# A change to a kernel

A Trainium2 kernel in Tile. Each change is traced through the code before it is run; then its result is given, and at the end why.

## The inputs

From the reference program:

~~~python
D_MODEL = 2048
BATCH = 1
SEQ = 256
DEPTH = 2
GRID_W = 64
CTX_LEN = 256
N_MIXERS = 4
ROPE_BASE = 10000.0
EPS = 1e-6
NEG_INF = -1e30
BLOCK = 128
HEAD_DIM = 128
SWA_HEADS = D_MODEL // HEAD_DIM
SWA_KV_HEADS = SWA_HEADS // 4
SWA_WINDOW = BLOCK
SWA_WIDTH = SWA_HEADS * HEAD_DIM
SWA_IN = SWA_WIDTH + 2 * SWA_KV_HEADS * HEAD_DIM + SWA_WIDTH
MLA_HEADS = D_MODEL // HEAD_DIM
MLA_Q_RANK = 512
MLA_KV_RANK = 256
MLA_NOPE = 128
MLA_ROPE = 64
MLA_V = 128
MLA_WIDTH = MLA_HEADS * MLA_V
MLA_IN = MLA_Q_RANK + MLA_KV_RANK + MLA_ROPE + MLA_WIDTH
HYENA_WIDTH = D_MODEL
HYENA_ORDER = 2
HYENA_BANDS = 16
HYENA_EMB = 1 + 2 * HYENA_BANDS
HYENA_HIDDEN = 64
HYENA_CONV = 3
HYENA_DECAY_TARGET = 1e-2
HYENA_FAST_DECAY = 0.3
HYENA_SLOW_DECAY = 1.5
HYENA_IN = (HYENA_ORDER + 1) * HYENA_WIDTH + HYENA_WIDTH
DIFF_HEADS = D_MODEL // (2 * HEAD_DIM)
DIFF_WIDTH = DIFF_HEADS * 2 * HEAD_DIM
DIFF_IN = 4 * DIFF_WIDTH
~~~

The reference program's inputs, by name, type and shape:

~~~text
x: float32 [1, 256, 2048]
c: float32 [1, 2048]
ctx: float32 [1, 256, 2048]
c_ctx: float32 [2048]
norm_g: float32 [2, 2048]
ada_w: float32 [2, 2048, 6144]
ada_b: float32 [2, 6144]
swa_w_in: float32 [1, 2048, 5120]
swa_q_g: float32 [1, 128]
swa_k_g: float32 [1, 128]
swa_sink: float32 [1, 16]
swa_w_out: float32 [1, 2048, 2048]
mla_w_in: float32 [1, 2048, 2880]
mla_qa_g: float32 [1, 512]
mla_kva_g: float32 [1, 256]
mla_w_qb: float32 [1, 512, 3072]
mla_w_kvb: float32 [1, 256, 4096]
mla_qn_nope_g: float32 [1, 128]
mla_qn_pe_g: float32 [1, 64]
mla_kn_nope_g: float32 [1, 128]
mla_kn_pe_g: float32 [1, 64]
mla_w_out: float32 [1, 2048, 2048]
hyena_w_in: float32 [0, 2048, 8192]
hyena_conv_w: float32 [0, 3, 6144]
hyena_conv_b: float32 [0, 6144]
hyena_f_w1: float32 [0, 33, 64]
hyena_f_b1: float32 [0, 64]
hyena_f_w2: float32 [0, 64, 64]
hyena_f_b2: float32 [0, 64]
hyena_f_freq: float32 [0, 2, 64]
hyena_f_w3: float32 [0, 64, 8192]
hyena_skip: float32 [0, 2, 2048]
hyena_w_out: float32 [0, 2048, 2048]
diff_w_in: float32 [0, 2048, 8192]
diff_q_g: float32 [0, 128]
diff_k_g: float32 [0, 128]
diff_lq1: float32 [0, 128]
diff_lk1: float32 [0, 128]
diff_lq2: float32 [0, 128]
diff_lk2: float32 [0, 128]
diff_subln_g: float32 [0, 256]
diff_w_out: float32 [0, 2048, 2048]
~~~

## The kernel

This version passes the check below. Parts that the changes do not touch are left out, as marked.

~~~python
# ... lines 1 to 3 stand in the diff
import concourse.bass as bass
import concourse.tile as tile
from concourse import mybir
from concourse.bass_utils import run_bass_kernel_spmd
from concourse._compat import with_exitstack
F32 = mybir.dt.float32
F32R = mybir.dt.float32r
BF16 = mybir.dt.bfloat16
AF = mybir.ActivationFunctionType
ALU = mybir.AluOpType
AX = mybir.AxisListType.X
PSUM = bass.MemoryType.PSUM
P = 128
KT = 16
D = 2048
NX = 256
# ... lines 20 to 25 left out
POOL = 0.0
# ... lines 27 to 34 left out
LAT_TQ = 2.061
FRAC = [0.32, 0.64, 0.82, 1.0]
G1, G1CUT = 0.9, 29
XONLY = 9
WB = 3
# ... lines 40 to 45 stand in the diff
def _win_pieces():
    out = []
    for k0, nk in GROUPS:
        for c in range(6):
            for u in range(0, nk, 2):
                out.append((k0 + u, min(2, nk - u), c))
# ... lines 52 to 74 stand in the diff
    def small(n, tag):
        return sp.tile([P, n], F32, tag=tag, name=nm(tag), bufs=6)
    def mmps():
        return pm.tile([P, 512], F32, tag="mm", name=nm("mm"))
    def tpps():
        return ps_.tile([P, 512], F32, tag="s", name=nm("tp"))
    def sps():
        return ps_.tile([P, 512], F32, tag="s", name=nm("s"))
    def htile(dt=F32R):
        return hp.tile([P, 512], dt, tag="h", name=nm("h"))
    def atile(dt=F32):
        return ap_.tile([P, 512], dt, tag="acc", name=nm("acc"))
    def ktile(dt=F32R):
        return bp.tile([P, 512], dt, tag="k", name=nm("k"))
    def qtile(dt=F32R):
        return bp.tile([P, 512], dt, tag="q", name=nm("q"), bufs=4)
    def ntile(dt=F32):
        return sp.tile([P, 256], dt, tag="kn", name=nm("kn"), bufs=3)
    def f(t):
        return t.bitcast(F32)
    def split(src, hi, lo):
        S.copy(hi, src)
        V.tensor_tensor(lo, src, f(hi), op=ALU.subtract)
    clock = [0.0]
    pend = []
    queue = []
# ... lines 101 to 116 stand in the diff
    def defer(us, fn, key=None):
        pend.append((clock[0] + us, fn, key))
    def run_due():
        while True:
            due = [e for e in pend if e[0] <= clock[0]]
# ... lines 122 to 124 left out
            pend.remove(e)
            e[1]()
    def ensure(key):
        for e in [x for x in pend if x[2] == key]:
            if e in pend:
                pend.remove(e)
                e[1]()
    def flush():
        while pend:
            e = min(pend, key=lambda x: x[0])
            pend.remove(e)
            e[1]()
    def piece(src, n, gen, split_it=True, key=None):
        queue.append(dict(src=src, n=n, gen=gen, split=split_it, key=key))
    def call(fn, key=None):
        queue.append(dict(src=None, gen=fn, key=key))
    def ahead():
        i = head[0]
        wk = {"w": AHEAD_DMA if i >= FIRST else -1, "k": AHEAD_K}
        n = {"w": 0, "k": 0}
        for j in range(i, min(len(queue), i + 40)):
            t = queue[j]
            if t["src"] is None:
                continue
            kind = t.get("kind", "w")
            if "raw" not in t and n[kind] <= wk[kind]:
                if kind == "w":
# ... lines 152 to 158 stand in the diff
            t = queue[j]
            if t["src"] is None or not t["split"]:
                continue
            if n > AHEAD_SPLIT or "raw" not in t:
                break
            if "w" not in t:
                c = t["n"]
                hi = wp.tile([P, 1024], F32R, tag="whi", name=nm("whi"), bufs=2)
                lo = wp.tile([P, 1024], F32R, tag="wlo", name=nm("wlo"), bufs=2)
                S.copy(hi[:, :c], t["raw"][:, :c])
                cut = c - int(c * t.get("pool", POOL)) // 64 * 64
                if cut:
                    V.tensor_tensor(lo[:, :cut], t["raw"][:, :cut], f(hi[:, :cut]), op=ALU.subtract)
                if cut < c:
                    G.tensor_tensor(lo[:, cut:c], t["raw"][:, cut:c], f(hi[:, cut:c]),
                                    op=ALU.subtract)
                t["w"] = (hi, lo)
            n += 1
    def step():
        if cur[0] is None:
            if head[0] >= len(queue):
                return False
            t = queue[head[0]]
            if t.get("wait") and t["wait"] not in done:
# ... lines 183 to 190 left out
            args = t["w"] if t["split"] else (t["raw"],)
# ... lines 192 to 212 left out
    def until(key):
        while key not in done:
            run_due()
            if not step():
                if not pend:
                    raise AssertionError(key)
                e = min(pend, key=lambda x: x[0])
                pend.remove(e)
                e[1]()
    def rsq(dst, src, n, eps):
        V.tensor_scalar(dst, src, eps, None, ALU.add)
        G.tensor_tensor(dst, dst, mhalf[:, :n], op=ALU.pow)
    mhalf = cp.tile([P, 16], F32, tag="mhalf", name="mhalf")
    V.memset(mhalf, -0.5)
    ones = cp.tile([P, P], F32, tag="ones", name="ones")
    V.memset(ones, 1.0)
    cc = const("cc", [P, 2, KT])
    ident = const("ident", [P, P])
    sil = cp.tile([P, KT, 32], F32, tag="sil", name="sil")
    V.memset(sil, 0.0)
    ce = tmp()[:, :2 * KT]
    cev = ce.rearrange("p (v k) -> p v k", v=2)
    S.activation(cev, cc, AF.Exp, scale=-1.0)
    V.tensor_scalar(ce, ce, 1.0, None, ALU.add)
    V.reciprocal(ce, ce)
    V.tensor_tensor(sil[:, :, 0:2], cc.rearrange("p v k -> p k v"),
                    cev.rearrange("p v k -> p k v"), op=ALU.mult)
    xk = {}
# ... lines 241 to 247 stand in the diff
            sq = tmp()
            S.activation(sq, t, AF.Square)
            V.tensor_tensor(ssq[kt % 2], ssq[kt % 2], sq, op=ALU.add)
    V.tensor_tensor(ssq[0], ssq[0], ssq[1], op=ALU.add)
    adab = const("adab", [P, 2, 48])
    normg = const("normg", [P, 2, KT])
    ada = [cp.tile([P, 2, 48], F32, tag=f"ada{i}", name=f"ada{i}") for i in range(2)]
    def ada_finish(ps, layer, cols, m, then):
        sb = tmp()
        V.tensor_copy(sb[:, :m * P], ps[:, :m * P])
        def later():
            tp = tpps()
            if len(cols) == 2:
                for i in range(2):
                    mm(tp[:, :64], sb[:, :P], ident[:, 64 * i:64 * (i + 1)], i == 0, i == 1)
# ... lines 263 to 266 left out
            for j, cs in enumerate(cols):
                i = 0
                while i < len(cs):
                    e = i + 1
                    while e < len(cs) and cs[e] == cs[e - 1] + 1:
                        e += 1
                    c0, n = cs[i], e - i
                    V.tensor_tensor(ada[layer][:, :, c0:c0 + n], tpv[:, 32 * j:32 * j + 2, i:e],
                                    adab[:, layer, c0:c0 + n].unsqueeze(1).to_broadcast([P, 2, n]),
                                    op=ALU.add)
                    i = e
            then()
        return later
    def ada_g(layer, k0, b):
        sl = slice(16 + k0, 16 + k0 + b)
        V.scalar_tensor_tensor(ada[layer][:, :, sl], ada[layer][:, :, sl], 1.0,
# ... lines 283 to 291 stand in the diff
        n = m * P
        off = sum(P * KT * 2 * x[1] * P for x in BATCHES[:bi])
        box = {}
        out = []
        def gen(q):
            def g(w):
                if q == 0:
                    box["ps"] = sps()
                    box["w"] = []
                r = 512 // n
                half = 4 // ng
# ... lines 303 to 311 stand in the diff
        for q in range(npc):
            src = a["ada0"][off + q * P * 512:off + (q + 1) * P * 512].rearrange("(p n) -> p n", p=P)
            out.append(dict(src=src, n=512, gen=gen(q), split=False, key=None, kind="k"))
        def fin():
            cols = []
            for j in range(ng):
                cols.append([k0 + nt if nt < b else 16 + k0 + nt - b
                             for nt in range(j * m, (j + 1) * m)])
            defer(LAT_ADA, ada_finish(box["ps"], 0, cols, m, lambda: ada_g(0, k0, b)), ("ada0", bi))
        out.append(dict(src=None, gen=fin, key=None))
        return out
    def ada_rest_tasks(sec, hf):
        box = {}
        out = []
        def gen(ck):
# ... lines 327 to 334 stand in the diff
            out.append(dict(src=a["ada1"][sec, hf, ck], n=1024, gen=gen(ck), split=False, key=None))
        def fin():
            cols = [[16 * sec + 8 * hf + 2 * j + i for i in range(2)] for j in range(4)]
            then = (lambda: ada_g(1, 8 * hf, 8)) if sec == 1 else (lambda: None)
            defer(LAT_ADA, ada_finish(box["ps"], 1, cols, 2, then), ("ada1", sec))
        out.append(dict(src=None, gen=fin, key=None))
        return out
    gv = {}
    def gate_prepare(layer, nv, alloc):
        gv[layer] = dict(cb=[])
        def one(i):
            def g():
                if i == 0:
                    gv[layer]["acc"] = ntile()[:, :64 * nv].rearrange("p (v n q) -> p v n q", v=nv, n=KT)
# ... lines 349 to 355 stand in the diff
                gv[layer]["cb"].append(t)
            return dict(src=None, gen=g, key=None)
        return [one(i) for i in range(4 * nv)]
    def gate0_tile(i):
# ... lines 360 to 362 left out
        return sp.tile([P, 512], F32, tag=tag, name=nm("cb"), bufs=3 if tag == "p" else 2)
    def gate_ada_tasks(layer, nv):
        out = []
        def gen(n, hf):
            def g(w):
                for q in range(2):
                    for v in range(nv):
# ... lines 370 to 373 left out
                        V.scalar_tensor_tensor(jk, w[:, sl], 0.5, cb, op0=ALU.mult, op1=ALU.mult,
                                               accum_out=gv[layer]["acc"][:, v, n, c0:c0 + 1])
# ... lines 376 to 378 left out
        for n in range(KT):
            for hf in range(2):
                out.append(dict(src=a["adag"][layer, n, hf], n=1024, gen=gen(n, hf), split=False,
# ... lines 382 to 385 left out
                V.tensor_reduce(d[:, v], gv[layer]["acc"][:, v], axis=AX, op=ALU.add)
            V.tensor_tensor(d, d, adab[:, layer, 32:48].unsqueeze(1).to_broadcast([P, nv, KT]),
                            op=ALU.add)
        out.append(dict(src=None, gen=fin, key=("adag", layer)))
# ... lines 390 to 425 left out
        S.activation(dst_hi, t, AF.Identity, bias=ad[:, v, kt:kt + 1])
        V.scalar_tensor_tensor(dst_lo, t, ad[:, v, kt:kt + 1], f(dst_hi),
                               op0=ALU.add, op1=ALU.subtract)
    box = {}
    h = {}
    def make_h0(kt):
        hi, lo = htile(), htile()
        for v in range(2):
            vs = slice(v * NX, (v + 1) * NX)
            norm_mod(hi[:, vs], lo[:, vs], xk[kt][:, vs], box["rb"][:, vs], 0, v, kt)
        h[kt] = (hi, lo)
    acc = {}
    cps = {}
    def qkv_piece(gi, k0, nk, kt0, n, c):
        def g(wh, wl):
            if kt0 == k0:
                cps[c] = [mmps() for _ in range(4)]
# ... lines 443 to 452 left out
    def qkv_evac(gi, c):
        def g():
            for t in range(4):
                if gi == 0:
                    acc[c, t] = atile()
                    S.copy(acc[c, t], cps[c][t])
# ... lines 459 to 466 stand in the diff
            if gi == len(GROUPS) - 1 and 2 <= c:
                swa_q(0, c - 2)
        return g
    def force(bi):
        return dict(src=None, gen=lambda: ensure(("ada0", bi)), key=None)
    gb = cp.tile([P, 384], F32, tag="gb", name="gb")
    gcol = cp.tile([P, 4], F32, tag="gcol", name="gcol")
    sinkb = cp.tile([P, HQ], F32, tag="sinkb", name="sinkb")
    nsink = cp.tile([P, HQ], F32, tag="nsink", name="nsink")
    masks = cp.tile([P, 3, P], BF16, tag="masks", name="masks")
    def rope_table(name, src, g, dim):
        qr = dim // 4
        t = cp.tile([P, 2, 2, dim], F32, tag=name, name=name)
        V.tensor_tensor(t[:, 0], src[:, 0], g.unsqueeze(1).to_broadcast([P, 2, dim]), op=ALU.mult)
# ... lines 481 to 483 left out
            dv = t[:, 1, tt].rearrange("p (b t) -> p b t", b=2)
            V.tensor_tensor(dv[:, :, :qr], sv[:, :, :qr], gv[:, :, qr:], op=ALU.mult)
            V.tensor_tensor(dv[:, :, qr:], sv[:, :, qr:], gv[:, :, :qr], op=ALU.mult)
        return t
# ... lines 488 to 499 stand in the diff
        tabs["k2"] = rope_table("rk_t2", rope2, gb[:, 320:384], 64)
    def rope(dst, scr, src, tab, tt, nh, dim):
        qr = dim // 4
        n = nh * dim
        V.tensor_tensor(dst[:, :n].rearrange("p (h d) -> p h d", h=nh),
                        src.rearrange("p (h d) -> p h d", h=nh),
                        tab[:, 0, tt].unsqueeze(1).to_broadcast([P, nh, dim]), op=ALU.mult)
        s4 = src.rearrange("p (h b t) -> p h b t", h=nh, b=2)
        d4 = scr[:, :n].rearrange("p (h b t) -> p h b t", h=nh, b=2)
        t4 = tab[:, 1, tt].rearrange("p (b t) -> p b t", b=2).unsqueeze(1).to_broadcast([P, nh, 2, 2 * qr])
        V.tensor_tensor(d4[:, :, :, :qr], s4[:, :, :, qr:], t4[:, :, :, :qr], op=ALU.mult)
        V.tensor_tensor(d4[:, :, :, qr:], s4[:, :, :, :qr], t4[:, :, :, qr:], op=ALU.mult)
        V.tensor_tensor(dst[:, :n], dst[:, :n], scr[:, :n], op=ALU.add)
    def sumsq(src, nh, dim, dst, scale):
        scr = tmp()
        for j in range(nh):
            S.activation(scr[:, :dim], src[:, j * dim:(j + 1) * dim], AF.Square, scale=scale,
                         accum_out=dst[:, j:j + 1])
    def pv_t(pa, nk):
        out = []
        for kp in range(nk // 2):
# ... lines 521 to 525 left out
            ph = sp.tile([P, 512], F32R, tag="pth", name=nm("pth"), bufs=2)
            pl = sp.tile([P, 512], F32R, tag="ptl", name=nm("ptl"), bufs=2)
            split(tp, ph, pl)
            out.append((ph, pl))
        return out
    def pv_m(pts, vs, ops):
        nk = 2 * len(pts)
        for kp, (ph, pl) in enumerate(pts):
            for u in range(2):
                kk = 2 * kp + u
                vh, vl = vs(kk)
                sl = slice(u * 256, (u + 1) * 256)
                mm3(ops, vh, vl, ph[:, sl], pl[:, sl], kk == 0, kk == nk - 1)
# ... lines 539 to 545 stand in the diff
        if g % 2 == 0:
            for t in range(4):
                kvacc[t] = acc[0, t] if g == 0 else reload(3, t)
        gs = slice((g % 2) * P, (g % 2 + 1) * P)
        gv = slice(256 + (g % 2) * P, 256 + (g % 2 + 1) * P)
# ... lines 551 to 566 left out
        for t in range(4):
            ts_ = slice(t * P, (t + 1) * P)
            split(kvacc[t][:, gv], vh[:, ts_], vl[:, ts_])
        def later():
# ... lines 571 to 574 left out
            split(tp, kh, kl)
        defer(LAT_PREP, later, ("kv", g))
        kT[g] = (kh, kl)
        vt[g] = (vh, vl)
    def swa_q(p, t):
        g, pr = divmod(p, 2)
        cs = slice(pr * 256, (pr + 1) * 256)
        if g == 0:
# ... lines 583 to 589 stand in the diff
        V.tensor_scalar(rq, ss[:, :2], float(P), EPS * P, ALU.mult, ALU.add)
        G.tensor_tensor(rq, rq, mhalf[:, :2], op=ALU.pow)
        if t < 2:
            src = tmp()
            rope(src, src[:, 256:], q, tabs["q"], t, 2, P)
# ... lines 595 to 597 left out
        def later():
# ... lines 599 to 602 left out
            if t < 2:
                split(tp, qh, ql)
            else:
                S.activation(qh, tp, AF.Copy, scale=gcol[:, 0:1])
# ... lines 607 to 609 left out
    def swa_unit(p, t):
        g, pr = divmod(p, 2)
# ... lines 612 to 656 left out
    def gate_tasks(wsrc, hd, n, dst):
        box = {}
        out = []
        def gen(hf):
            def g(wh, wl):
                if hf == 0:
                    box["ps"] = mmps()
                ps = box["ps"]
                for u in range(8):
                    kt = hf * 8 + u
                    us = slice(u * P, (u + 1) * P)
# ... lines 668 to 679 left out
        out.append(dict(src=None, gen=fin, key=("gate", n, hd)))
# ... lines 681 to 686 left out
    first = ada_first_tasks(0)
# ... lines 688 to 697 left out
    for gi, (k0, nk) in enumerate(GROUPS):
        main = []
        for c in range(6):
            while pi < len(wins) and wins[pi][2] == c and k0 <= wins[pi][0] < k0 + nk:
                kt0, n, _ = wins[pi]
# ... lines 703 to 734 left out
    x1, x1d = {}, {}
    ssq1 = {}
    h1 = [{}, {}]
    def o0_split(v, hd):
        if v == 0:
            o0[hd] = (htile(), htile())
        vs = slice(v * NX, (v + 1) * NX)
        split(sg[hd][:, vs], o0[hd][0][:, vs], o0[hd][1][:, vs])
    def out0_tasks(v0, v1, n, cuts=(0, 8, 16)):
        box = {}
        out = []
        vs = slice(v0 * NX, (v1 + 1) * NX)
        def gen(ka, kb):
            def g(wh, wl):
                if ka == 0:
                    box["ps"] = mmps()
                for kt in range(ka, kb):
                    us = slice((kt - ka) * P, (kt - ka + 1) * P)
                    oh, ol = o0[kt]
                    mm3(box["ps"][:, vs], wh[:, us], wl[:, us], oh[:, vs], ol[:, vs],
                        kt == 0, kt == KT - 1)
# ... lines 756 to 758 left out
        for ka, kb in zip(cuts, cuts[1:]):
            hf, u = divmod(ka, 8)
            out.append(dict(src=a["wout"][n, hf][:, u * P:(u + kb - ka) * P], n=(kb - ka) * P,
                            gen=gen(ka, kb), split=True, key=None, wt=WB if v0 < v1 else 1))
        def fin():
            if v0 == 0:
                x1[n] = atile()
            for v in range(v0, v1 + 1):
                fin_half(n, v, box["ps"][:, v * NX:(v + 1) * NX])
        out.append(dict(src=None, gen=fin, key=("x1", v0, v1, n), wt=0))
        return out
# ... lines 770 to 781 stand in the diff
        else:
            t = tmp()[:, :NX]
            S.activation(t, x1[n][:, vs], AF.Square)
            V.tensor_tensor(ssq1[v][:, :NX], ssq1[v][:, :NX], t, op=ALU.add)
        if n == (KT - 1 if v == 0 or XONLY == 0 else XONLY - 1):
            def mk(rb):
                box["rb", v] = rb
                if v == 1:
                    for kt in range(KT):
                        norm1(1, kt)
            defer(2.0, lambda: rms_bcast(ssq1[v], 2, mk, 3.0), ("h1", v))
    def norm1(v, kt):
        vs = slice(v * NX, (v + 1) * NX)
        hi, lo = [t[:, vs] for t in o0[kt]]
        norm_mod(hi, lo, x1[kt][:, vs], box["rb", v][:, :NX], 1, v, kt)
        h1[v][kt] = (hi, lo)
    out0 = [dict(src=None, gen=lambda: None, key=None, wait="o0a")]
# ... lines 799 to 801 left out
    out0.append(dict(src=None, gen=lambda: None, key=None, wait="o0b"))
# ... lines 803 to 808 left out
    out0.append(dict(src=None, gen=lambda: None, key=None, wait="o0c"))
# ... lines 810 to 821 left out
    for p in range(8):
        for hd in (2 * p, 2 * p + 1):
            until(("gate", NT, hd))
        if p == 7:
            for hd in range(12):
                o0_split(0, hd)
            done.add("o0a")
        t_start = clock[0]
        for t in range(4):
# ... lines 831 to 833 left out
            if p == 7 and t == 2:
                ensure(("t", 7, 1))
                pump(clock[0] + 3.0)
# ... lines 837 to 839 left out
                done.add("o0b")
# ... lines 841 to 846 left out
    flush()
    for hd in range(16):
        o0_split(1, hd)
    done.add("o0c")
# ... lines 851 to 857 stand in the diff
    def mwy_piece(pr):
        def g(wh, wl):
            if pr == 0:
                box["y"] = [mmps() for _ in range(2)]
            for t in range(2):
                for u in range(2):
# ... lines 864 to 867 left out
                    mm3(box["y"][t], hh[:, ts_], hl[:, ts_], wh[:, ws], wl[:, ws],
                        kt == 0, kt == KT - 1)
                    yield
        return g
    def mwx_piece(pr):
        def g(wh, wl):
            if pr == 0:
                box["x"] = [sps() for _ in range(2)] + [mmps() for _ in range(2)]
            for t in range(4):
                for u in range(2):
# ... lines 878 to 881 left out
                    mm3(box["x"][t][:, :320], hh[:, ts_], hl[:, ts_], wh[:, ws], wl[:, ws],
# ... lines 883 to 904 left out
    def lat_x():
# ... lines 906 to 908 left out
        for t in range(4):
# ... lines 910 to 915 left out
            ck = tmp()
# ... lines 917 to 1049 left out
    def mla_unit(p, j):
# ... lines 1051 to 1067 left out
        def vs(kk):
# ... lines 1069 to 1094 left out
    for p in range(8):
# ... lines 1096 to 1104 left out
        kvt = dict(src=a["wkvb"][p], n=1024, gen=kv_task(p), split=True, key=None)
        if p > 1:
            kvt["wait"] = ("adone", p - 2)
        dq.append(kvt)
        if p < 7:
            dq += mla_gate_tasks(p + 1, 0)
        dq.append(dict(src=None, gen=lambda: None, key=("kvq", p)))
    dq += mla_gate_tasks(7, 1)
    queue.extend(dq)
    def out1_tasks(n, cuts=(0, 8, 16)):
        box = {}
        out = []
        def gen(ka, kb):
            def g(wh, wl):
                if ka == 0:
                    box["ps"] = mmps()
                for kt in range(ka, kb):
                    us = slice((kt - ka) * P, (kt - ka + 1) * P)
                    mm3(box["ps"][:, :NX], wh[:, us], wl[:, us], *o1[kt], kt == 0, kt == KT - 1)
                    if kt % 2 == 1:
                        yield
            return g
        for ka, kb in zip(cuts, cuts[1:]):
            hf, u = divmod(ka, 8)
            out.append(dict(src=a["mwo"][n, hf][:, u * P:(u + kb - ka) * P], n=(kb - ka) * P,
# ... lines 1130 to 1140 stand in the diff
    early = [out1_tasks(n, (0, 8, 12, 16)) for n in range(EARLY1)]
    for t in early:
        queue.extend(t[:2])
    queue.append(dict(src=None, gen=lambda: None, key=None, wait="o1"))
    for t in early:
        queue.extend(t[2:])
    for n in range(EARLY1, KT):
        queue.extend(out1_tasks(n))
    def o1_split(p):
        for j in range(2):
            o1[2 * p + j] = halves.pop(0), halves.pop(0)
            split(sg1[p][:, j, :], *o1[2 * p + j])
    ensure(("h1", 0))
    until(("kvq", 0))
    for p in range(8):
        until(("kvq", p))
        until(("gate", NX, 2 * p))
# ... lines 1158 to 1161 left out
        if p == 7:
            until(("gate", NX, 15))
# ... lines 1164 to 1166 left out
            done.add("o1a")
        for j in range(2):
            t_start = clock[0]
            mla_unit(p, j)
            if p < 7 or j == 0:
                pump(t_start + (PER_M if p < 7 else PER_ML))
    flush()
    for p in range(6, 8):
        o1_split(p)
# ... lines 1176 to 1181 stand in the diff
    row = np.repeat(np.arange(rows, dtype=np.float32), 64)
    col = np.tile(np.arange(64, dtype=np.float32), rows)
    half = dim // 2
    inv = (1.0 / (np.float32(10000.0) ** (np.arange(0, half, 2, dtype=np.float32) / np.float32(half)))).astype(np.float32)
    ar = row[:, None] * inv[None, :]
    ac = col[:, None] * inv[None, :]
    ang = np.concatenate([ar, ar, ac, ac], axis=-1).astype(np.float32)
    cos, sin = np.cos(ang), np.sin(ang)
    qr = half // 2
    sgn = np.ones(dim, np.float32)
    sgn[:qr] = -1
    sgn[half:half + qr] = -1
    t = np.stack([cos, sin * sgn]).astype(np.float32)
    return np.ascontiguousarray(t.reshape(2, 2, P, dim).transpose(2, 0, 1, 3))
def _cols(v):
    return np.asarray(v).reshape(-1, P).T
def _layout(i):
    C = np.ascontiguousarray
    o = {}
    o["cc"] = C(np.stack([_cols(i["c"][0]), _cols(i["c_ctx"])], 1))
    o["ident"] = np.eye(P, dtype=np.float32)
    o["adab"] = C(np.stack([_cols(i["ada_b"][0]), _cols(i["ada_b"][1])], 1))
    o["normg"] = C(np.stack([_cols(i["norm_g"][0]), _cols(i["norm_g"][1])], 1))
    xT = np.concatenate([i["x"][0].T, i["ctx"][0].T], 1)
    o["xT"] = C(xT.reshape(KT, P, NT).transpose(1, 0, 2))
    aw = i["ada_w"][0].reshape(KT, P, 48, P)
    parts = []
    for k0, b in BATCHES:
        m, ng, _, npc = _ada_shape(b)
# ... lines 1211 to 1241 left out
    o["wkvb"] = C(kb.reshape(2, P, 8, 512).transpose(2, 1, 0, 3).reshape(8, P, 1024))
    def bc(*vs):
        return C(np.broadcast_to(np.concatenate(vs)[None], (P, sum(len(v) for v in vs))))
    o["gb"] = bc(i["swa_q_g"][0], i["swa_k_g"][0], i["mla_qn_pe_g"][0], i["mla_kn_pe_g"][0])
    o["gb2"] = bc(i["mla_qa_g"][0], i["mla_kva_g"][0], i["mla_qn_nope_g"][0], i["mla_kn_nope_g"][0])
    o["gcol"] = C(np.stack([i["swa_q_g"][0], i["swa_k_g"][0], i["mla_qn_nope_g"][0],
                            i["mla_kn_nope_g"][0]], 1))
    o["sinkb"] = bc(i["swa_sink"][0])
    o["rope1"] = _tables(128)
    o["rope2"] = _tables(64)
    import ml_dtypes
    qi = np.arange(P)[:, None]
    ki = np.arange(P)[None, :]
    neg = np.float32(-1e30)
    mk = np.stack([np.where(ki <= qi, np.float32(0), neg), np.where(ki >= qi, np.float32(0), neg),
                   np.eye(P, dtype=np.float32)], 1)
    o["masks"] = C(mk.astype(ml_dtypes.bfloat16))
    return o
def kernel(**inputs):
    used = ("x", "c", "ctx", "c_ctx", "norm_g", "ada_w", "ada_b", "swa_w_in", "swa_q_g", "swa_k_g",
            "swa_sink", "swa_w_out", "mla_w_in", "mla_qa_g", "mla_kva_g", "mla_w_qb", "mla_w_kvb",
            "mla_qn_nope_g", "mla_qn_pe_g", "mla_kn_nope_g", "mla_kn_pe_g", "mla_w_out")
    arrays = _layout({k: np.asarray(inputs[k]) for k in used})
    nc = bacc.Bacc("TRN2", target_bir_lowering=False, num_devices=1)
    aps = {n: nc.dram_tensor(n, v.shape, mybir.dt.from_np(v.dtype), kind="ExternalInput").ap()
# ... lines 1267 to 1273 stand in the diff
    res = run_bass_kernel_spmd(nc, [arrays], core_ids=[0])
    outT = np.asarray(res.results[0]["out"])
    return np.ascontiguousarray(outT.reshape(D, NX).T)[None]
~~~

## The check

Each version is built for the chip and then run in the instruction-level simulator with its race detector on. The run must end, and the outputs must be finite and agree with the reference within bounds. A version can fail by a data race, a semaphore race, a deadlock, NaN or inf, wrong values, a read of memory that it has not written, or a refusal by the build. The simulator fills memory that was never written with NaN and refuses most reads of bytes that still belong to an earlier tile. Tile gives a tile its slot at its first write; tiles of one tag take their slots in the order in which the code first writes them, while other ready work may be reordered; a deadlock over slots is found when the kernel is built.

## Change 1, to the kernel above

~~~diff
--- before.py
+++ after.py
@@ -1,3 +1,4 @@
+import heapq
 import numpy as np
 from contextlib import ExitStack
 import concourse.bacc as bacc
@@ -40,6 +41,327 @@
 NORM0, NORM1 = 0, 0.95
 LAT_PREP, LAT_T, LAT_M, LAT_KV, LAT_Q = 11.613, 7.0, 3.5, 12.878, 11.691
 PAIR, PAIR_LAST, PER_M, PER_ML = 36.4, 23.522, 15.054, 13.26
+class View:
+    __slots__ = ("t", "ops", "idx", "parts", "dtype")
+    def __init__(self, t, ops, idx, parts, dtype):
+        self.t, self.ops, self.idx, self.parts, self.dtype = t, ops, idx, parts, dtype
+    @property
+    def shape(self):
+        return (self.parts,) + self.idx.shape
+    def _with(self, op, idx, parts=None, dtype=None):
+        return View(self.t, self.ops + (op,), idx, parts or self.parts, dtype or self.dtype)
+    def __getitem__(self, key):
+        key = key if isinstance(key, tuple) else (key,)
+        lo, hi, _ = key[0].indices(self.parts)
+        return self._with(("get", key), self.idx[key[1:]], hi - lo)
+    def rearrange(self, pattern, **sizes):
+        left, right = [_axes(x) for x in pattern.split("->")]
+        assert left[0] == ["p"] and right[0] == ["p"]
+        dims = []
+        for n, group in zip(self.idx.shape, left[1:]):
+            known = 1
+            for x in group:
+                known *= sizes.get(x, 1)
+            for x in group:
+                dims.append((x, sizes.get(x, n // known)))
+        names = [x for x, _ in dims]
+        order = [names.index(x) for group in right[1:] for x in group]
+        idx = self.idx.reshape([n for _, n in dims]).transpose(order)
+        size = dict(dims)
+        shape = [int(np.prod([size[x] for x in group])) for group in right[1:]]
+        return self._with(("re", pattern, sizes), idx.reshape(shape))
+    def unsqueeze(self, d):
+        return self._with(("un", d), np.expand_dims(self.idx, d - 1))
+    def to_broadcast(self, shape):
+        return self._with(("bc", list(shape)), np.broadcast_to(self.idx, shape[1:]))
+    def bitcast(self, dt):
+        return self._with(("bit", dt), self.idx, dtype=dt)
+    def mask(self):
+        m = 0
+        for b in np.unique(self.idx.ravel() >> 5):
+            m |= 1 << int(b)
+        return m
+    def real(self):
+        x = self.t.real
+        for op in self.ops:
+            if op[0] == "get":
+                x = x[op[1]]
+            elif op[0] == "re":
+                x = x.rearrange(op[1], **op[2])
+            elif op[0] == "un":
+                x = x.unsqueeze(op[1])
+            elif op[0] == "bc":
+                x = x.to_broadcast(op[1])
+            else:
+                x = x.bitcast(op[1])
+        return x
+def _axes(text):
+    out, inside = [], None
+    for w in text.replace("(", " ( ").replace(")", " ) ").split():
+        if w == "(":
+            inside = []
+        elif w == ")":
+            out.append(inside)
+            inside = None
+        elif inside is not None:
+            inside.append(w)
+        else:
+            out.append([w])
+    return out
+class ToBe:
+    def __init__(self, pool, shape, dt, tag, bufs, name, space):
+        self.pool, self.shape, self.dt, self.tag = pool, shape, dt, tag
+        self.bufs, self.name, self.space = bufs, name, space
+        self.real = None
+        self.writes, self.reads = [], []
+        self.users = 0
+        self.slot = None
+        self.done = 0.0
+class Node:
+    __slots__ = ("eng", "emit", "occ", "lat", "key", "n", "deps", "outs", "left", "ready", "start",
+                 "end", "news", "tiles", "alt", "need", "order")
+    def __init__(self, eng, emit, occ, lat, key, n):
+        self.eng, self.emit, self.occ, self.lat, self.key, self.n = eng, emit, occ, lat, key, n
+        self.deps, self.order, self.outs, self.news = [], [], [], []
+        self.ready, self.start, self.end, self.alt = 0.0, None, None, None
+SEM = 40.0
+DMA_LAT, DMA_RATE = 2000.0, 320.0
+class Plan:
+    def __init__(self, tc):
+        self.tc, self.nc = tc, tc.nc
+        self.nodes, self.tags = [], {}
+        self.clock, self.lead_us = [0.0], 0.0
+    def pool(self, real, bufs, space="SB"):
+        plan = self
+        class Pool:
+            def tile(_, shape, dt, tag=None, name=None, bufs_=None, bufs=bufs):
+                t = ToBe(real, list(shape), dt, tag, bufs, name, space)
+                plan.tags.setdefault((space, tag), []).append(t)
+                idx = np.arange(int(np.prod(shape[1:]))).reshape(shape[1:])
+                return View(t, (), idx, shape[0], dt)
+        return Pool()
+    def dram(self, shape, dt, name):
+        t = ToBe(None, list(shape), dt, None, 0, name, bass.MemoryType.DRAM)
+        return View(t, (), np.arange(int(np.prod(shape[1:]))).reshape(shape[1:]), shape[0], dt)
+    def lead(self, us):
+        plan = self
+        class Lead:
+            def __enter__(_):
+                _.was, plan.lead_us = plan.lead_us, us
+            def __exit__(_, *x):
+                plan.lead_us = _.was
+        return Lead()
+    def engine(self, name):
+        plan = self
+        real = {"PE": self.nc.tensor, "DVE": self.nc.vector, "ACT": self.nc.scalar,
+                "POOL": self.nc.gpsimd, "SP": self.nc.sync}[name]
+        class Engine:
+            def __getattr__(_, op):
+                def call(*args, **kw):
+                    plan.add(name, real, op, args, kw)
+                return call
+        return Engine()
+    def add(self, eng, real, op, args, kw):
+        outs = [args[0]] + ([kw["accum_out"]] if "accum_out" in kw else [])
+        ins = [x for x in args[1:] if isinstance(x, View)]
+        ins += [v for k, v in kw.items() if isinstance(v, View) and k != "accum_out"]
+        if op == "dma_start":
+            outs = [x for x in outs if isinstance(x, View)]
+        occ, lat = self.cost(eng, op, args, kw, ins)
+        def emit():
+            r = [x.real() if isinstance(x, View) else x for x in args]
+            k = {n: x.real() if isinstance(x, View) else x for n, x in kw.items()}
+            getattr(real, op)(*r, **k)
+        self.node(eng, emit, occ, lat, outs, ins)
+    def group(self, eng, calls, occ, lat):
+        real = {"PE": self.nc.tensor}[eng]
+        outs, ins = [], []
+        for op, args, kw in calls:
+            outs.append(args[0])
+            ins += [x for x in list(args[1:]) + list(kw.values()) if isinstance(x, View)]
+        def emit():
+            for op, args, kw in calls:
+                getattr(real, op)(*[x.real() if isinstance(x, View) else x for x in args],
+                                  **{n: x.real() if isinstance(x, View) else x for n, x in kw.items()})
+        self.node(eng, emit, occ, lat, outs, ins)
+    def node(self, eng, emit, occ, lat, outs, ins):
+        v = Node(eng, emit, occ, lat, self.clock[0] - self.lead_us, len(self.nodes))
+        deps, order = set(), set()
+        tiles = {}
+        for x in ins:
+            tiles.setdefault(id(x.t), [x.t, 0, 0])[1] |= x.mask()
+        for x in outs:
+            tiles.setdefault(id(x.t), [x.t, 0, 0])[2] |= x.mask()
+        for t, r, w in tiles.values():
+            for m, e in t.writes:
+                if m & (r | w):
+                    (order if e.eng == eng == "PE" else deps).add(e.n)
+            if w:
+                for m, e in t.reads:
+                    if m & w:
+                        (order if e.eng == eng else deps).add(e.n)
+                t.writes = [(m & ~w, e) for m, e in t.writes if m & ~w]
+                t.reads = [(m & ~w, e) for m, e in t.reads if m & ~w]
+                t.writes.append((w, v))
+            if r:
+                t.reads.append((r, v))
+            if not t.users and t.space != bass.MemoryType.DRAM:
+                v.news.append(t)
+            t.users += 1
+        v.deps, v.order = sorted(deps - {v.n}), sorted(order - deps - {v.n})
+        v.tiles = [t for t, _, _ in tiles.values()]
+        self.nodes.append(v)
+    def cost(self, eng, op, args, kw, ins):
+        n = 1
+        for d in args[0].shape[1:]:
+            n *= d
+        for x in ins:
+            n = max(n, int(np.prod(x.shape[1:]))) if eng != "PE" else n
+        psum = any(isinstance(x, View) and x.t.space == bass.MemoryType.PSUM for x in list(args) + ins)
+        if eng == "PE":
+            if op == "transpose":
+                return 109.0, 275.0
+            f32 = args[1].dtype == F32 if len(args) > 1 else kw["lhsT"].dtype == F32
+            occ = 4 * n / 2.4 + 200 if f32 else max(54.0, 0.428 * n + 8)
+            return occ, occ + 165
+        if eng == "DVE":
+            d = n / 0.96 + 150
+            if op == "tensor_scalar" and not psum:
+                d = n / 1.92 + 160
+            if op in ("memset",):
+                d = n / 0.96 + 60
+            if op == "reciprocal":
+                d = 8 * n / 0.96 + 150
+            if any(int(np.prod(x.shape[1:])) == 1 for x in ins) and n > 1:
+                d += 60
+            return d - 65 + (80 if "accum_out" in kw else 0) * 0, d + (80 if "accum_out" in kw else 0)
+        if eng == "ACT":
+            d = 165 + 0.833 * n + 60 * sum(int(np.prod(x.shape[1:])) == 1 for x in ins[1:])
+            if "accum_out" in kw:
+                d += 193
+            return d - 50, d
+        if eng == "POOL":
+            return (700.0, 720.0) if n < 3 else (1010.0, 1030.0)
+        b = 4 * n * args[0].shape[0]
+        return 60.0, b
+    def settle(self):
+        nodes = self.nodes
+        users = {}
+        for v in nodes:
+            v.outs = []
+            for t in v.tiles:
+                users[id(t)] = users.get(id(t), 0) + 1
+        for v in nodes:
+            v.left = len(v.deps) + len(v.order)
+            for d in v.deps:
+                nodes[d].outs.append((v, True))
+            for d in v.order:
+                nodes[d].outs.append((v, False))
+        engines = ("PE", "DVE", "ACT", "POOL", "SP")
+        free = dict.fromkeys(engines, 0.0)
+        pipe = [0.0]
+        waiting = {e: [] for e in engines}
+        able = {e: [] for e in engines}
+        parked = {}
+        head = dict.fromkeys(self.tags, 0)
+        slots = {}
+        for tag, tiles in self.tags.items():
+            slots[tag] = [(0.0, i, None) for i in range(max(t.bufs for t in tiles))]
+        left = users
+        def offer(v):
+            for t in v.news:
+                if t.slot is None:
+                    parked[id(t)] = v
+                    return
+            heapq.heappush(waiting[v.eng], (max([v.ready] + [t.slot for t in v.news]), v.n, v))
+        def give(tag):
+            tiles = self.tags[tag]
+            while head[tag] < len(tiles) and slots[tag]:
+                t = tiles[head[tag]]
+                head[tag] += 1
+                if not t.users:
+                    continue
+                s = min(slots[tag], key=lambda s: (s[2] not in (None, t.dt), s[0], s[1]))
+                slots[tag].remove(s)
+                t.slot, t.place = s[:2]
+                v = parked.pop(id(t), None)
+                if v is not None:
+                    offer(v)
+        for tag in self.tags:
+            give(tag)
+        for v in nodes:
+            if not v.left:
+                offer(v)
+        out = []
+        while len(out) < len(nodes):
+            best = None
+            for e in engines:
+                if able[e]:
+                    at = free[e]
+                elif waiting[e]:
+                    at = max(free[e], waiting[e][0][0])
+                else:
+                    continue
+                if best is None or at < best[0]:
+                    best = (at, e)
+            if best is None:
+                stuck = [v for v in nodes if v.start is None][:6]
+                raise AssertionError(("stuck", len(out), [(v.n, v.eng, v.left, [(t.name, t.slot) for t in v.news]) for v in stuck]))
+            at, e = best
+            while waiting[e] and waiting[e][0][0] <= at:
+                _, _, v = heapq.heappop(waiting[e])
+                heapq.heappush(able[e], (v.key, v.n, v))
+            _, _, v = heapq.heappop(able[e])
+            v.start = at
+            free[e] = at + v.occ
+            if e == "SP":
+                begin = max(at + v.occ, pipe[0])
+                pipe[0] = begin + v.lat / DMA_RATE
+                v.end = pipe[0] + DMA_LAT
+            else:
+                v.end = at + v.lat
+            out.append(v)
+            for w, full in v.outs:
+                if full:
+                    w.ready = max(w.ready, v.end + (SEM if w.eng != e else 25.0))
+                else:
+                    w.ready = max(w.ready, at + v.occ)
+                w.left -= 1
+                if not w.left:
+                    offer(w)
+            for t in v.tiles:
+                t.done = max(t.done, v.end if e != "PE" else at + v.occ + 120)
+                left[id(t)] -= 1
+                if not left[id(t)] and t.space != bass.MemoryType.DRAM:
+                    tag = (t.space, t.tag)
+                    slots[tag].append((t.done + SEM, t.place, t.dt))
+                    give(tag)
+        return sorted(out, key=lambda v: (v.start, v.n))
+    def emit(self):
+        order = self.settle()
+        homes = {}
+        size = {tag: max(int(np.prod(t.shape[1:])) for t in ts) for tag, ts in self.tags.items()}
+        for v in order:
+            for t in v.tiles:
+                if t.real is None:
+                    if t.space == bass.MemoryType.DRAM:
+                        t.real = self.tc.dram_tile(t.shape, t.dt, name=t.name)
+                        continue
+                    tag = (t.space, t.tag)
+                    own = t.bufs == 1
+                    had = homes.get((tag, t.place))
+                    if had is None or had[0] != t.dt:
+                        had = homes[tag, t.place] = t.dt, t.pool.tile(
+                            t.shape if own else [P, size[tag]], t.dt,
+                            tag=f"{t.tag}_{t.place}", name=f"{t.name}_{t.place}", bufs=1)
+                    x = had[1]
+                    if not own:
+                        x = x[:, :int(np.prod(t.shape[1:]))]
+                        if len(t.shape) == 3:
+                            x = x.rearrange("p (a b) -> p a b", b=t.shape[2])
+                    t.real = x
+            v.emit()
+        return order
 def _ada_shape(b):
     m = -(-2 * b // 4)
     return m, 2 * b // m, 2 * b * P, KT * 2 * b * P // 512
@@ -52,23 +374,23 @@
     return out
 @with_exitstack
 def tile_hybrid_two_layer(ctx: ExitStack, tc: tile.TileContext, a: dict):
-    nc = tc.nc
-    PE, V, S, G = nc.tensor, nc.vector, nc.scalar, nc.gpsimd
-    cp = ctx.enter_context(tc.tile_pool(name="cp", bufs=1))
-    hp = ctx.enter_context(tc.tile_pool(name="hp", bufs=32))
-    ap_ = ctx.enter_context(tc.tile_pool(name="accp", bufs=24))
-    bp = ctx.enter_context(tc.tile_pool(name="bp", bufs=8))
-    wp = ctx.enter_context(tc.tile_pool(name="wp", bufs=4))
-    sp = ctx.enter_context(tc.tile_pool(name="sp", bufs=2))
-    pm = ctx.enter_context(tc.tile_pool(name="pm", bufs=4, space=PSUM))
-    ps_ = ctx.enter_context(tc.tile_pool(name="psp", bufs=4, space=PSUM))
+    plan = Plan(tc)
+    PE, V, S, G, SP = [plan.engine(x) for x in ("PE", "DVE", "ACT", "POOL", "SP")]
+    cp = plan.pool(ctx.enter_context(tc.tile_pool(name="cp", bufs=1)), 1)
+    hp = plan.pool(ctx.enter_context(tc.tile_pool(name="hp", bufs=32)), 32)
+    ap_ = plan.pool(ctx.enter_context(tc.tile_pool(name="accp", bufs=24)), 24)
+    bp = plan.pool(ctx.enter_context(tc.tile_pool(name="bp", bufs=8)), 8)
+    wp = plan.pool(ctx.enter_context(tc.tile_pool(name="wp", bufs=4)), 4)
+    sp = plan.pool(ctx.enter_context(tc.tile_pool(name="sp", bufs=2)), 2)
+    pm = plan.pool(ctx.enter_context(tc.tile_pool(name="pm", bufs=4, space=PSUM)), 4, bass.MemoryType.PSUM)
+    ps_ = plan.pool(ctx.enter_context(tc.tile_pool(name="psp", bufs=4, space=PSUM)), 4, bass.MemoryType.PSUM)
     uid = [0]
     def nm(s):
         uid[0] += 1
         return f"{s}{uid[0]}"
     def const(name, shape, dt=F32):
         t = cp.tile(shape, dt, tag=name, name=name)
-        nc.sync.dma_start(t, a[name])
+        SP.dma_start(t, a[name])
         return t
     def tmp():
         return sp.tile([P, 512], F32, tag="t2k", name=nm("t"), bufs=4)
@@ -101,16 +423,33 @@
     head = [0]
     done = set()
     cur = [None]
-    def mm(ps, l, r, start, stop, **k):
-        PE.matmul(ps, lhsT=l, rhs=r, start=start, stop=stop, **k)
+    plan.clock = clock
+    run = []
+    class together:
+        def __init__(self, extra=0.0):
+            self.extra = extra
+        def __enter__(self):
+            run.append([])
+        def __exit__(self, *x):
+            calls = run.pop()
+            occ = self.extra + sum(c[3] for c in calls)
+            plan.group("PE", [c[:3] for c in calls], occ, occ + 165.0)
+    def mm(ps, l, r, start, stop, share=1, **k):
         n = 1
         for d in r.shape[1:]:
             n *= d
-        clock[0] += (n / 2400.0 + 0.003) * (4 if l.dtype == F32 else 1)
+        occ = (4 * n / 2.4 / share + 10 if l.dtype == F32 else max(54.0, 0.428 * n + 10))
+        c = ("matmul", (ps,), dict(lhsT=l, rhs=r, start=start, stop=stop, **k), occ)
+        if run:
+            run[-1].append(c)
+        else:
+            plan.group("PE", [c[:3]], occ, occ + 165.0)
+        clock[0] += (n / 2400.0 + 0.003) * (4 if l.dtype == F32 else 1) / share
     def mm3(ps, lh, ll, rh, rl, first, last):
-        mm(ps, lh, rh, first, False)
-        mm(ps, lh, rl, False, False)
-        mm(ps, ll, rh, False, last)
+        with together():
+            mm(ps, lh, rh, first, False)
+            mm(ps, lh, rl, False, False)
+            mm(ps, ll, rh, False, last)
     def tr(dst, src):
         PE.transpose(dst, src, ident)
         clock[0] += 0.109
@@ -152,7 +491,7 @@
                     t["raw"] = wp.tile([P, 1024], F32, tag="raw", name=nm("raw"))
                 else:
                     t["raw"] = ktile(F32)
-                nc.sync.dma_start(t["raw"][:, :t["n"]], t["src"])
+                SP.dma_start(t["raw"][:, :t["n"]], t["src"])
             n[kind] += 1
         n = 0
         for j in range(i, min(len(queue), i + 40)):
@@ -241,7 +580,7 @@
     ssq = [qtile(F32) for _ in range(2)]
     for kt in range(KT):
         t = xk[kt] = htile(F32) if kt < KT - 1 else qtile(F32)
-        nc.sync.dma_start(t, a["xT"][:, kt, :])
+        SP.dma_start(t, a["xT"][:, kt, :])
         if kt < 2:
             S.activation(ssq[kt], t, AF.Square)
         else:
@@ -283,9 +622,8 @@
                                normg[:, layer, k0:k0 + b].unsqueeze(1).to_broadcast([P, 2, b]),
                                op0=ALU.add, op1=ALU.mult)
     def mm_ada(ps, ck, j, w, n, half=1):
-        mm(ps[32 * j:32 * j + 32, :n], sil[:, ck, :], w, ck < half, ck >= KT - half,
+        mm(ps[32 * j:32 * j + 32, :n], sil[:, ck, :], w, ck < half, ck >= KT - half, 4,
            tile_position=(0, 32 * j))
-        clock[0] -= 0.75 * (n / 600.0)
     def ada_first_tasks(bi):
         k0, b = BATCHES[bi]
         m, ng, per_ck, npc = _ada_shape(b)
@@ -303,9 +641,10 @@
                 box["w"] += [(q * r + u, w[:, u * n:(u + 1) * n]) for u in range(r)]
                 if len(box["w"]) < 4:
                     return
-                for i, wu in box["w"]:
-                    ck, j = divmod(i, ng)
-                    mm_ada(box["ps"], ck, j + ng * (ck % half), wu, n, half)
+                with together(330.0):
+                    for i, wu in box["w"]:
+                        ck, j = divmod(i, ng)
+                        mm_ada(box["ps"], ck, j + ng * (ck % half), wu, n, half)
                 box["w"] = []
                 yield
             return g
@@ -327,8 +666,9 @@
             def g(w):
                 if ck == 0:
                     box["ps"] = mmps()
-                for j in range(4):
-                    mm_ada(box["ps"], ck, j, w[:, j * 256:(j + 1) * 256], 256)
+                with together(330.0):
+                    for j in range(4):
+                        mm_ada(box["ps"], ck, j, w[:, j * 256:(j + 1) * 256], 256)
                 yield
             return g
         for ck in range(KT):
@@ -349,7 +689,7 @@
                 t = alloc(i)
                 if layer == 0:
                     G.tensor_copy(t[:, :1], f(h[2][1][:, :1]))
-                nc.sync.dma_start(t, a["crow"][i].partition_broadcast(P))
+                SP.dma_start(t, a["crow"][i].partition_broadcast(P))
                 th = tmp()
                 S.activation(th, t, AF.Tanh, scale=0.5)
                 V.scalar_tensor_tensor(t, th, 1.0, t, op0=ALU.add, op1=ALU.mult)
@@ -459,8 +799,8 @@
                 else:
                     V.tensor_tensor(acc[c, t], acc[c, t], cps[c][t], op=ALU.add)
                 if gi == len(GROUPS) - 1 and c >= 2:
-                    d = tc.dram_tile([P, 512], F32, name=nm("spill"))
-                    nc.sync.dma_start(d, acc[c, t])
+                    d = plan.dram([P, 512], F32, name=nm("spill"))
+                    SP.dma_start(d, acc[c, t])
                     acc[c, t] = d
             if gi == len(GROUPS) - 1 and c == 0:
                 swa_kv(0)
@@ -488,12 +828,12 @@
     tabs = {}
     def tables():
         for t, n in ((gb, "gb"), (gcol, "gcol"), (sinkb, "sinkb"), (masks, "masks")):
-            nc.sync.dma_start(t, a[n])
+            SP.dma_start(t, a[n])
         V.tensor_scalar(nsink, sinkb, -1.0, None, ALU.mult)
         rope1 = tmp().rearrange("p (a t d) -> p a t d", a=2, t=2)
-        nc.sync.dma_start(rope1, a["rope1"])
+        SP.dma_start(rope1, a["rope1"])
         rope2 = tmp()[:, :256].rearrange("p (a t d) -> p a t d", a=2, t=2)
-        nc.sync.dma_start(rope2, a["rope2"])
+        SP.dma_start(rope2, a["rope2"])
         tabs["q"] = rope_table("rq_t", rope1, gb[:, 0:128], 128)
         tabs["k"] = rope_table("rk_t", rope1, gb[:, 128:256], 128)
         tabs["q2"] = rope_table("rq_t2", rope2, gb[:, 256:320], 64)
@@ -539,7 +879,7 @@
     kT, vt, kvacc, qT, sg = {}, {}, {}, {}, {}
     def reload(c, t):
         t2 = atile()
-        nc.sync.dma_start(t2, acc[c, t])
+        SP.dma_start(t2, acc[c, t])
         return t2
     def swa_kv(g):
         kh, kl, vh, vl = ktile(), ktile(), ktile(), ktile()
@@ -583,7 +923,7 @@
             q = acc[1, t][:, cs]
         else:
             q = ntile()
-            nc.sync.dma_start(q, acc[(2, 4, 5)[g - 1], t][:, cs])
+            SP.dma_start(q, acc[(2, 4, 5)[g - 1], t][:, cs])
         ss = small(4, "ss")
         sumsq(q, 2, P, ss, P ** -0.5)
         rq = sp.tile([P, 2], F32, tag="rq", name=nm("rq"), bufs=6)
@@ -770,12 +1110,12 @@
     def fin_half(n, v, ps):
         vs = slice(v * NX, (v + 1) * NX)
         xres = tmp()[:, :NX]
-        nc.sync.dma_start(xres, a["xT"][:, n, vs])
+        SP.dma_start(xres, a["xT"][:, n, vs])
         V.scalar_tensor_tensor(x1[n][:, vs], ps, ada[0][:, v, 32 + n:33 + n],
                                xres, op0=ALU.mult, op1=ALU.add)
         if v == 0:
-            x1d[n] = tc.dram_tile([P, NX], F32, name=nm("x1d"))
-            nc.sync.dma_start(x1d[n], x1[n][:, vs])
+            x1d[n] = plan.dram([P, NX], F32, name=nm("x1d"))
+            SP.dma_start(x1d[n], x1[n][:, vs])
         if v not in ssq1:
             ssq1[v] = atile()
             S.activation(ssq1[v][:, :NX], x1[n][:, vs], AF.Square)
@@ -851,7 +1191,7 @@
     until("x1")
     gb2 = [atile() for _ in range(2)]
     for i in range(2):
-        nc.sync.dma_start(gb2[i], a["gb2"][:, i * 512:(i + 1) * 512])
+        SP.dma_start(gb2[i], a["gb2"][:, i * 512:(i + 1) * 512])
     lat = {}
     halves = [o0[kt][i][:, NX:] for kt in range(KT) for i in range(2)]
     halves_x = [o0[kt][i][:, :NX] for kt in range(KT) for i in range(2)]
@@ -1130,11 +1470,11 @@
                             gen=gen(ka, kb), split=True, key=None))
         def fin():
             xr = tmp()
-            nc.sync.dma_start(xr[:, :NX], x1d[n])
+            SP.dma_start(xr[:, :NX], x1d[n])
             y = tmp()
             V.scalar_tensor_tensor(y[:, :NX], box["ps"][:, :NX], ada[1][:, 0, 32 + n:33 + n],
                                    xr[:, :NX], op0=ALU.mult, op1=ALU.add)
-            nc.sync.dma_start(a["out"][n], y[:, :NX])
+            SP.dma_start(a["out"][n], y[:, :NX])
         out.append(dict(src=None, gen=fin, key=("out1", n)))
         return out
     queue.append(dict(src=None, gen=lambda: None, key=None, wait="o1a"))
@@ -1176,6 +1516,7 @@
     done.add("o1")
     until(("out1", KT - 1))
     flush()
+    return plan.emit()
 def _tables(dim):
     n = NX
     rows = n // 64
@@ -1267,7 +1608,7 @@
            for n, v in arrays.items()}
     aps["out"] = nc.dram_tensor("out", (KT, P, NX), F32, kind="ExternalOutput").ap()
     with tile.TileContext(nc, schedule_with_timeline_sim=True) as tc:
-        with tc.manual_schedule(engines={mybir.EngineType.PE}):
+        with tc.manual_schedule():
             tile_hybrid_two_layer(tc, aps)
     if not nc.is_finalized():
         nc.finalize()
~~~

### Trace

1. Hunks in order.
- Import of `heapq`.
- New `View`, `ToBe`, `Node` and `Plan`: they record every instruction, choose an order with a greedy simulation in `settle`, then build the real tiles and instructions in `emit`.
- Pools are wrapped: SBUF tags `h`, `acc`, `k`, `q`, `t2k` and others, PSUM tags `mm` and `s` (4 slots each). Real tags become `{tag}_{place}` with `bufs=1`.
- `mm`, `mm3` and the ada matmuls become grouped nodes.
- All `nc.sync.dma_start` become `SP.dma_start`. DRAM spills become `plan.dram`.
- `manual_schedule()` now covers all engines, and `plan.emit()` is called at the end.

2. Do the views reproduce the operands? `cc.rearrange("p v k -> p k v")`: `_axes` gives `[p],[v],[k]`, idx (2,16) becomes (16,2), and `real()` replays the same call. `"p (v n q) -> p v n q", v=nv, n=KT` has q = 64·nv/(nv·16) = 4. `tab[:, 0, tt].unsqueeze(1).to_broadcast([P, nh, dim])`: `expand_dims(idx, 0)` then a broadcast to (nh, dim). The names and shapes hold.

3. Are operands lost in `add`? Outputs are `args[0]` and `accum_out`; every other View, positional or keyword, is an input. For `SP.dma_start(a["out"][n], y[:, :NX])`, `args[0]` is a plain AP: it is filtered from `outs`, and cost uses only its `.shape`. `PE.transpose(dst, src, ident)` has both inputs. `bias=` and `scale=` views are inputs. `G.tensor_tensor` on `mhalf` stays in SBUF. No illegal operand is added.

4. Are dependences inside one tile kept? The mask has one bit per 32 elements. A partial write in a block erases the earlier writer from the list, yet first takes it as a dependence through `if m & (r | w)`, so later readers are covered transitively. WAR uses `t.reads` the same way. In-place updates such as `ssq[0]` have both r and w. Hazards inside one logical tile are preserved. The emit order is by `(start, n)`, and each edge puts the successor's start at least `occ` later, which is positive for every engine (DVE at n=1 still has about 86 ns).

5. Space. `h` had 32 slots of 512 and becomes `h_0..h_31` with one slot each; `mm_0..3` and `s_0..3` still use 8 banks. Sizes are the maximum of the tag, as before. Growth is nil.

6. Two dtypes in one place. `if had is None or had[0] != t.dt` opens a new real tile under the same tag with one slot. Its first write needs the old real tile's release, so no access to the old one may stand behind that write on the same engine, or depend on work that does. This holds if a logical tile never starts before its predecessor's last user. The question passes to step 7.

7. Who waits for a slot? `if not t.users and t.space != ...: v.news.append(t)` puts the tile only in the news of its first user in program order. `offer` parks a node only for `v.news`, and its time is `max([v.ready] + [t.slot for t in v.news])`. Another writer of the same tile waits only if it has a dependence on that first user. Dependences come from overlapping masks. For two writers of disjoint columns whose masks do not overlap there is none.

8. Run it on `swa_kv`: `split(kvacc[t][:, gv], vh[:, ts_], vl[:, ts_])` for t = 0..3. t=0 writes elements 0..127, mask bits 0..3: first user, news = [vh]. t=1 writes 128..255, bits 4..7: `m & (r | w)` is 0 against t=0, so no dep and no order; `t.users` is 2, so no news. The t=2 and t=3 copies are the same. If `k` is full, t=0 is parked while t=1..3 enter `waiting` as soon as `kvacc` is ready. Nothing in the pop or the start checks `t.slot`.

9. Does `emit` catch this? By then `give` has filled every `t.place`. The early copy takes `homes[tag, place]`, the real tile that the previous logical tile still uses. Dependences between logical tiles are not recorded; they exist only through the slot time. The instruction is therefore emitted before the predecessor's last reader. Tile sees a well-ordered write followed by a read of one real tile, so synchronisation is legal and the reader gets the newer data.

10. Does it happen, or do slots always come in time? In `make_h0` at kt=15, 14 or 15 `xk` slots have been returned and 30 `h` slots hold hi/lo, so the last pair just fits; the exposure there is narrow. For `k`, four groups of four tiles use 8 slots, and the call sites are not printed. PSUM tag `s` has 4 slots shared by scores, transposes and `mwx_piece`. The heap looks over the whole kernel: whenever PE has no lower-key ready node, it takes any ready one. A bank filled by several disjoint column writes has its first write held for the slot and the others free. The lines that fill `tp` in `pv_t` and the scores in `swa_unit` are left out, but `ph[:, sl]` with two 256-wide halves shows `tp` holding separate column blocks per bank. With four contended slots, an early second write is probable.

11. A second PSUM question: `start=True` clears the bits of the whole 2 KiB bank in the written quadrants, as the Trainium skill's PSUM page states. `node` does not order PE groups in disjoint columns, so a group's start may fall between another's start and its continuation. `mm3` is one node, and `mm_ada` shares columns, so these keep order. Score groups with several nodes are in left-out lines; the point stays open.

12. Other failures. The step-6 swap could turn an early write into a slot cycle where F32 and F32R meet (`h`, `k`, `q` among others); PSUM is all F32, so there the result is only stale or overwritten data. `settle` stops if stuck, yet slots are served in creation order and nodes may overtake, so no certain cycle is seen. `plan.dram` has writer-to-reader edges for spills.

13. Weighing: translation, dependences inside tiles and space hold. The slot guard covers only a tile's first user, and disjoint-column writers bypass it. Contended PSUM banks make this the first likely failure, with finite but wrong results; a build deadlock on a dtype swap is less likely. As far as this guard goes, it would be enough for a pass that every such writer starts after its slot's time. The forecast is wrong values.

Verdict before the run: it gives wrong values (chance of passing: 36 in 100).

### Result

The version deadlocked.

~~~text
DeadlockException: Deadlock detected!
Tile k943_7_2182 (needed by I-2183, InstTensorTensor from kernel.py::174) is waiting for a slot of tag 'k_7' of pool 'bp' (bufs=1); all of that tag's slots are held by k45_7_141.
If the tiles on a line above must be live at the same time, raise bufs= for their tag or give some of them another tag.
  line 1610, in kernel: with tile.TileContext(nc, schedule_with_timeline_sim=True) as tc:
~~~

## Trying a fix

Steps 7 to 9 and 12 found it: `k943_7_2182`'s `InstTensorTensor` bypasses its slot's time while `k45_7_141` holds `k_7`; likely a later-column `vl` write of `split`. Every writer must wait. Step 11's open bank gap, the same column-only test, is closed too.

~~~diff
--- before.py
+++ after.py
@@ -195,5 +195,5 @@
         for t, r, w in tiles.values():
             for m, e in t.writes:
-                if m & (r | w):
+                if m & (r | w) or (e.eng == eng == "PE" and t.space == PSUM):
                     (order if e.eng == eng == "PE" else deps).add(e.n)
             if w:
@@ -206,5 +206,5 @@
             if r:
                 t.reads.append((r, v))
-            if not t.users and t.space != bass.MemoryType.DRAM:
+            if w and t.space != bass.MemoryType.DRAM:
                 v.news.append(t)
             t.users += 1
@@ -272,5 +272,5 @@
             for t in v.news:
                 if t.slot is None:
-                    parked[id(t)] = v
+                    parked.setdefault(id(t), []).append(v)
                     return
             heapq.heappush(waiting[v.eng], (max([v.ready] + [t.slot for t in v.news]), v.n, v))
@@ -285,6 +285,5 @@
                 slots[tag].remove(s)
                 t.slot, t.place = s[:2]
-                v = parked.pop(id(t), None)
-                if v is not None:
+                for v in parked.pop(id(t), []):
                     offer(v)
         for tag in self.tags:
~~~

Each writer now starts after its tile's slot time, which lies past the last user of the place, and readers follow writers. The old real tile's accesses therefore all precede the new dtype's first write. Parked nodes form a list, so none is lost. The added PE edges follow program order and close no cycle by themselves. The risk is `settle` getting stuck, since slots go in creation order, or a fault in left-out lines that the deadlock hid. Chance of passing: 77 in 100.

The patched version passed the check.

The run confirms that the deadlock is gone; the patched version was not run on a chip. The writer and `parked` hunks cure it. The PE hunk adds more order than the message called for and gives up reordering of PE groups on disjoint columns of a PSUM tile. No run tested it alone, and step 11's concern about score groups rests on left-out lines. Naming `vl` was likewise a guess.

## Why change 1 failed

A tile's slot guards every write to it. In the change's ordering pass, writers of disjoint columns whose masks do not overlap have no edge between them, so each needs the slot's time itself, unless an edge from a writer that waits for the slot holds it. The rule comes from the printed `node` and `offer`. Before the change Tile received the accesses in the code's order, with PE held to it by `manual_schedule`, and gave the slots itself, so a later tile got a place only after the earlier tile's last use.

On a chip. The build stops while the instructions are being ordered, so no program exists and nothing reaches a chip.

The trace in hindsight. Steps 7 and 8 reached the defect, and step 8 picked a likely call. Step 9 then says that the early write lands in "the real tile that the previous logical tile still uses". That holds only when the dtype is unchanged.

Step 6 had quoted `had[0] != t.dt`, but only step 12 joined it to the early write, and neither step 12 nor step 13 followed it through the call of step 8. Step 10 said of `k` that "the call sites are not printed", though `swa_kv(0)` stands in `qkv_evac`, and it counted the tiles of the four groups without the F32 pieces from `t["raw"] = ktile(F32)` on the same tag. It then moved to PSUM, citing `ph[:, sl]`, which shows how `ph` is read and not how `tp` is written.

A slot deadlock is found at build, so it precedes any wrong value. The silent overwrite of the forecast was therefore never observed. The guard on the first user alone would permit it, and the patched version closes that way as well.

To carry over. Where a kernel computes its own order and slot places, check that every writer of a tile waits for the slot, either itself or through an edge from a writer that does; writers of disjoint columns may have no edge between them. Then follow an early writer through the place's reuse both with the same dtype and with a changed one: here the first would be an overwrite and the second is a slot deadlock at build.
